# A change to a kernel

A Trainium2 kernel in Tile. Each change is traced through the code before it is run; then its result is given, and at the end why.

## The inputs

From the reference program:

~~~python
D_MODEL = 1024
BATCH = 1
SEQ = 512
DEPTH = 1
N_HEADS = 16
HEAD_DIM = 64
N_KV_GROUPS = 4
HEADS_PER_GROUP = N_HEADS // N_KV_GROUPS
CMP_BLOCK = 32
CMP_STRIDE = 16
CMP_HIDDEN = 256
SEL_BLOCK = 64
N_SELECT = 16
WINDOW = 512
NSA_Q_BLOCK = 64
FORCE = 1e4
CONV_DIM = D_MODEL
CONV_WIDTH = 3
N_MEM = 256
MEM_HEADS = 4
MEM_HEAD_DIM = D_MODEL // MEM_HEADS
REL_BUCKETS = 32
REL_MAX_DIST = 128
D_FF = 2816
EPS = 1e-6
NEG = -1e30
NSA_WIDTH = N_HEADS * HEAD_DIM
KV_WIDTH = N_KV_GROUPS * HEAD_DIM
MEM_WIDTH = MEM_HEADS * MEM_HEAD_DIM
IN_SPLITS = (NSA_WIDTH, 6 * KV_WIDTH, 3 * N_HEADS, 3 * CONV_DIM, MEM_WIDTH, 3 * D_MODEL)
IN_WIDTH = NSA_WIDTH + 6 * KV_WIDTH + 3 * N_HEADS + 3 * CONV_DIM + MEM_WIDTH + 3 * D_MODEL
DEPTH_2 = 2
HEAD_DIM_2 = D_MODEL // N_HEADS
HD = N_HEADS * HEAD_DIM_2
D_FF_2 = ((8 * D_MODEL + 3 * 256 - 1) // (3 * 256)) * 256
PLE_DIM = 256
BLOCK_Q = 128
N_A = DEPTH_2 // 2
N_B = DEPTH_2 - N_A
_drawn_inputs = setup_inputs
def setup_inputs(seed=0):
    out = dict(first_inputs(seed))
    for name, value in second_inputs(seed + 1).items():
        if name != "x":
            out[name + "_2"] = value
    return out
def setup_inputs(seed=0):
    import zlib
    import numpy as np
    out = dict(_drawn_inputs(seed))
    spreads = {}
    factors = {'q_norm_g': 8.0,
     'k_norm_g': 8.0,
     'cmp_pe_k': 8.0,
     'cmp_pe_v': 4.69,
     'conv_b': 5.753,
     'mem_norm_g': 8.0,
     'mem_q_norm_g': 8.0,
     'mem_k_norm_g': 8.0,
     'ffn2_norm_g': 3.076,
     'attn_norm_g_2': 3.402,
     'shared_norm_g_2': 4.027,
     'shared_b_f_2': 5.988,
     'shared_k_norm_g_2': 8.0,
     'fox_q_norm_g_2': 8.0,
     'ple_norm_g_2': 46.756,
     'ffn_norm_g_2': 4.469}
    for name, (base, spread) in spreads.items():
        noise = np.random.default_rng([zlib.crc32(name.encode()), seed]).standard_normal(out[name].shape)
        drawn = base * np.exp(spread * noise) if base else spread * noise
        out[name] = __import__('jax').numpy.asarray(drawn.astype(out[name].dtype))
    for name, factor in factors.items():
        out[name] = (out[name] * factor).astype(out[name].dtype)
    return out
~~~

## The kernel

This version passes the check below. Parts that the changes do not touch are left out, as marked.

~~~python
import math
from contextlib import ExitStack
import numpy as np
import concourse.bass as bass
import concourse.tile as tile
from concourse import mybir
F32 = mybir.dt.float32
F32R = mybir.dt.float32r
BF16 = mybir.dt.bfloat16
AF = mybir.ActivationFunctionType
ALU = mybir.AluOpType
AX = mybir.AxisListType.X
P = 128
S = 512
D = 1024
KC = D // P
NT = S // P
FF = 2816
FC = FF // P
HD = 64
EPS = 1e-6
NEG = -1e30
CH = 1024
NM = 256
LV = 1040
LU = 384
EDGE = 24
def _stat(w):
    k, n = w.shape
    return w.reshape(k // P, P, n // P, P).transpose(2, 1, 0, 3)
def _mov(w):
    k, n = w.shape
    return w.reshape(2, 4, P, n // 256, 256).transpose(3, 0, 2, 1, 4)
def _padcols(w, n):
    return np.pad(w, ((0, 0), (0, n - w.shape[1])))
def _pcol(v):
    return v.reshape(-1, P).T
def _rep(v, n):
    return np.tile(v, n).reshape(-1, 1)
_COLS = [
# ... lines 41 to 45 left out
_OFF = {}
# ... lines 47 to 50 left out
NCOLS = _n
NSQ = 5
# ... lines 53 to 71 left out
def _pack(i):
# ... lines 73 to 94 left out
    a["w_c2"] = np.stack([np.tile(i[f"cmp_w2_{t}"][0].reshape(2, P, 64).transpose(1, 0, 2), (1, 1, 2)) for t in "kv"])
# ... lines 96 to 132 left out
class Net:
    def __init__(self, ctx, tc, a, out):
# ... lines 135 to 137 left out
        self.jobs, self.steps, self.pinned = None, 0, False
        self.tags = self.TAGS = ("d", "s", "t", "o")
        self.edge = ctx.enter_context(tc.tile_pool(name="edge", bufs=1, side="right"))
        self.edge.tile([P, EDGE], F32, name="edge", tag="edge")
        self.sb = ctx.enter_context(tc.tile_pool(name="sb", bufs=1))
        self.wp = ctx.enter_context(tc.tile_pool(name="wp", bufs=3))
        self.ps = ctx.enter_context(tc.tile_pool(name="ps", bufs=2, space=bass.MemoryType.PSUM))
        self.dr = ctx.enter_context(tc.tile_pool(name="dr", bufs=1, space=bass.MemoryType.DRAM))
    def t(self, pool, cols, tag, bufs=None, dt=F32, parts=P):
        self.uid += 1
        w = cols if pool is self.ps else -(-cols // 128) * 128 if dt == BF16 else -(-cols // 64) * 64
        x = pool.tile([parts, w], dt, name=f"{tag}_{self.uid}", tag=tag, bufs=bufs)
        return x if w == cols else x[:, :cols]
    def bank(self, tag):
        return self.t(self.ps, S, tag)
    def mm(self, out, lhs, rhs, **kw):
        i = self.nc.tensor.matmul(out, lhs, rhs, **kw)
        if self.pinned:
            self.tc.keep_in_program_order(i)
    def tr(self, out, src):
        i = self.nc.tensor.transpose(out, src, self.ident)
        if self.pinned:
            self.tc.keep_in_program_order(i)
    def dbank(self):
        self.turn += 1
        return self.bank(self.tags[self.turn % len(self.tags)])
    def split(self, h, lo, src, scale=None, on="act", lon="dve"):
        nc = self.nc
        if on == "act":
            nc.scalar.activation(h, src, AF.Copy, scale=1.0 if scale is None else scale)
        elif on == "pool":
            nc.gpsimd.tensor_scalar(h, src, 1.0 if scale is None else scale, 1.0, op0=ALU.mult, op1=ALU.mult)
        elif scale is None:
            nc.vector.tensor_copy(h, src)
        else:
            nc.vector.tensor_scalar(h, src, scale, None, op0=ALU.mult)
        hb = h.bitcast(F32)
        eng = nc.vector if lon == "dve" else nc.gpsimd
        if scale is None:
            eng.tensor_tensor(lo, src, hb, op=ALU.subtract)
        else:
            nc.vector.scalar_tensor_tensor(lo, src, scale, hb, op0=ALU.mult, op1=ALU.subtract)
    def weights(self, src, cols=CH, gain=None):
        nc = self.nc
        raw = self.t(self.wp, CH, "raw")
# ... lines 183 to 190 left out
        return h, lo
    def mm3(self, out, lh, ll, rh, rl, first, last):
        mm = self.mm
        mm(out, lh, rh, start=first, stop=False)
        mm(out, lh, rl, start=False, stop=False)
        mm(out, ll, rh, start=False, stop=last)
    def dense(self, ps, src, acts, gain=None, n=S, first=None):
        k = len(acts)
        for k0 in range(0, k, 8):
            k1 = min(k, k0 + 8)
            h, lo = first or self.weights(src[:, k0:k1].rearrange("p k n -> p (k n)"), (k1 - k0) * P, gain)
            for c in range(k0, k1):
                w = slice((c - k0) * P, (c - k0 + 1) * P)
                self.mm3(ps[:, :n], h[:, w], lo[:, w], acts[c][0][:, :n], acts[c][1][:, :n], c == 0, c == k - 1)
        self.finish()
    def dense_tok(self, src, acts, tiles, evac, gain=None):
# ... lines 207 to 217 left out
    def job(self, src, acts, post, gain=None, ahead=None):
        k = len(acts)
        def fetch():
            return self.weights(src.rearrange("p k n -> p (k n)"), k * P, gain), ahead and ahead()
        def steps(got):
            (h, lo), more = got
            ps = self.dbank()
# ... lines 225 to 232 left out
    def job_tok(self, src, acts, tiles, evac, gain=None):
        def fetch():
            return [self.weights(src[h].rearrange("p k n -> p (k n)"), CH, None if gain is None else gain[:, 4 * h : 4 * h + 4])
                    for h in range(2)]
        def steps(ws):
            for i in range(tiles):
                ps = self.dbank()
# ... lines 240 to 249 left out
    def begin(self, jobs):
        def run():
            got = jobs[0][0]()
            for n, (_, steps) in enumerate(jobs):
                now, got = got, jobs[n + 1][0]() if n + 1 < len(jobs) else None
                yield from steps(now)
        self.jobs, self.steps = run(), 0
    def feed(self, n):
        for _ in range(n):
            if self.jobs is None:
                return
            try:
                next(self.jobs)
                self.steps += 1
            except StopIteration:
                self.jobs = None
    def pace(self, upto):
        self.feed(max(0, int(upto) - self.steps))
    def log_exp_tables(self):
        self.tc.keep_in_program_order(self.nc.scalar.preload_act_table_set("natural_log_exp_and_others"))
    def rstd(self, out, ss, n, rows=P):
        nc = self.nc
        r = self.t(self.sb, S, "nrr")[:rows, :n]
        t = self.t(self.sb, S, "nrq", 2)[:rows, :n]
        nc.scalar.activation(r, ss, AF.Ln, bias=self.eps[:rows])
        nc.scalar.activation(r, r, AF.Exp, scale=-0.5)
        nc.vector.scalar_tensor_tensor(t, r, -0.5, r, op0=ALU.mult, op1=ALU.mult)
        nc.vector.scalar_tensor_tensor(t, ss, EPS, t, op0=ALU.add, op1=ALU.mult)
        nc.vector.scalar_tensor_tensor(out, t, 1.5, r, op0=ALU.add, op1=ALU.mult)
    def col(self, name):
        o, w = _OFF[name]
        return self.cols[:, o : o + w]
    def fold(self, xs, gname, acts, rB, n=S):
        acc = self.t(self.sb, S, "nra")[:, :n]
        for c in range(KC):
            self.fold_one(xs[c], gname, c, acts, acc, n)
        self.fold_end(acc, rB, n)
    def fold_one(self, x, gname, c, acts, acc, n=S):
        nc = self.nc
        g = None if gname is None else self.col(gname)[:, c : c + 1]
        self.split(acts[c][0][:, :n], acts[c][1][:, :n], x, g)
        if c == 0:
            nc.scalar.activation(acc, x, AF.Square)
        else:
            sq = self.t(self.sb, S, "nrq", 2)[:, :n]
            nc.scalar.activation(sq, x, AF.Square)
            nc.vector.tensor_tensor(acc, acc, sq, op=ALU.add)
    def fold_end(self, acc, rB, n=S):
        nc = self.nc
        def due():
            ss = self.bank("s")[:, :n]
            nc.tensor.matmul(ss, self.ones_d, acc, start=True, stop=True)
            self.rstd(rB, ss, n)
        self.due.append(due)
    def finish(self, todo=None):
        todo = self.due if todo is None else todo
        while todo:
            todo.pop(0)()
    def head_stats(self, tiles, sel, group, n=S, pool=None, tag="s", fill=0):
        nc = self.nc
        ss = self.bank(tag)[:16, :n]
        parts = []
        for k in range(len(tiles) + 1):
            if k < len(tiles):
                sq = self.t(self.sb, S, "nra")[:, :n]
                sh = self.t(self.sb, S, "nrq", 2, F32R)[:, :n]
                sl = self.t(self.sb, S, ("nrv", "nrr")[k % 2], dt=F32R)[:, :n]
                nc.scalar.activation(sq, tiles[k], AF.Square)
                self.split(sh, sl, sq)
                parts.append((sh, sl))
            if fill and k == 0:
                continue
            for j in ([k - 1] if fill else [k] if k < len(tiles) else []):
                self.feed(fill)
                r = 2 * j if group == 1 else j // 2
                for z, y in enumerate(parts[j]):
                    self.mm(ss, sel[:, 16 - r : 32 - r], y, start=j == 0 and z == 0, stop=j == len(tiles) - 1 and z == 1)
        r = self.t(self.sb, S, "nra")[:16, :n]
        self.rstd(r, ss, n, rows=16)
        rh, rl = (z[:, :n] for z in self.pair(pool or self.sb, "hr"))
        for z in (rh, rl):
            nc.gpsimd.memset(z.bitcast(F32), 0.0)
        self.split(rh[:16], rl[:16], r, on="dve")
        return rh, rl
    def head_norm(self, x, k, group, stats, gcol, n=S, tag="s"):
        nc = self.nc
        rh, rl = stats
        if group == 1:
            sel = self.sel_r[:, k * P : (k + 1) * P]
        else:
            sel = self.ident_r[:, k // 2 : k // 2 + 1].to_broadcast([P, P])
        b = self.bank(tag)[:, :n]
        self.mm(b, sel, rh, start=True, stop=False)
        self.mm(b, sel, rl, start=False, stop=True)
        nc.vector.scalar_tensor_tensor(x, x, gcol, b, op0=ALU.mult, op1=ALU.mult)
    def halves(self, pool, x, scale):
        h, lo = self.pair(pool, "hv", bufs=self.hv)
        self.split(h, lo, x, scale)
        return h, lo
    def stacked(self, pool, x, tag, scale=None, bufs=None):
        nc = self.nc
        h, lo = self.halves(pool, x, scale)
        out = []
        for b in range(2):
            z = self.t(pool, S, f"{tag}s{b}", bufs, F32R)
            own, other = slice(64 * b, 64 * b + 64), slice(64 - 64 * b, 128 - 64 * b)
            nc.sync.dma_start(z[own].bitcast(F32), h[own].bitcast(F32))
            nc.sync.dma_start(z[other].bitcast(F32), lo[own].bitcast(F32))
            out.append(z)
        return out
    def zeroed(self, pool, tag, bufs=1):
        out = []
        for k in range(bufs):
            zs = [self.t(pool, S, f"{tag}l{k}{b}", dt=F32R) for b in range(2)]
            for b, z in enumerate(zs):
                self.nc.gpsimd.memset(z[64 - 64 * b : 128 - 64 * b].bitcast(F32), 0.0)
            out.append(zs)
        return out
    def doubled(self, pool, x, tag, los, scale=None, bufs=None):
        nc = self.nc
        h, lo = self.halves(pool, x, scale)
        out = []
        for b in range(2):
            z = self.t(pool, S, f"{tag}d{b}", bufs, F32R)
            own, other = slice(64 * b, 64 * b + 64), slice(64 - 64 * b, 128 - 64 * b)
            nc.sync.dma_start(z[own].bitcast(F32), h[own].bitcast(F32))
            nc.sync.dma_start(z[other].bitcast(F32), h[own].bitcast(F32))
            nc.sync.dma_start(los[b][own].bitcast(F32), lo[own].bitcast(F32))
            out.append((z, los[b]))
        return out
    def scores(self, out, b, st, dbl, sc, dc, swap, first, last):
        mm = self.mm
        x, (y, lo) = st[b], dbl[b]
        if swap:
            mm(out, y[:, dc], x[:, sc], start=first, stop=False)
            mm(out, lo[:, dc], x[:, sc], start=False, stop=last)
        else:
            mm(out, x[:, sc], y[:, dc], start=first, stop=False)
            mm(out, x[:, sc], lo[:, dc], start=False, stop=last)
    def fold_halves(self, po, dst, half):
        h = slice(64 * half, 64 * half + 64)
        self.nc.scalar.activation(dst[h], po[64:], AF.Copy)
        self.nc.vector.tensor_tensor(dst[h], po[:64], dst[h], op=ALU.add)
    def pair(self, pool, tag, cols=S, bufs=None):
        return self.t(pool, cols, tag + "h", bufs, F32R), self.t(pool, cols, tag + "l", bufs, F32R)
    def pool(self, name, side="left"):
        return self.tc.tile_pool(name=name, bufs=1, side=side, reuse_waits="tile")
    def load_x(self, pool):
        xs = []
        for c in range(KC):
            x = self.t(pool, S, f"x{c}")
            self.nc.sync.dma_start(x, self.xd[c * P : (c + 1) * P, :])
            xs.append(x)
        return xs
    def store_x(self, xs):
        for c in range(KC):
            self.nc.sync.dma_start(self.xd[c * P : (c + 1) * P, :], xs[c])
    def ffn(self, name, xs, half, gname):
# ... lines 408 to 410 left out
        with self.pool("ff" + name, "right") as pool:
            u = []
            for j in range(FC):
                pa, pb = self.dbank(), self.dbank()
                self.dense(pa, wi[j, 0], self.h)
                self.dense(pb, wi[j, 1], self.h)
                ta = self.t(pool, S, "ta", 2)
                nc.vector.tensor_tensor(ta, pa, self.rB, op=ALU.mult)
                nc.scalar.activation(ta, ta, AF.Silu)
                nc.vector.tensor_tensor(ta, pb, ta, op=ALU.mult)
                hl = self.pair(pool, f"u{j}")
                self.split(hl[0], hl[1], ta)
                u.append(hl)
            acc = self.t(self.sb, S, "nra")
            for n in range(KC):
                ps = self.dbank()
                self.dense(ps, wo[n], u)
                t = self.t(pool, S, "ta", 2)
                nc.vector.scalar_tensor_tensor(t, ps, half, self.rB, op0=ALU.mult, op1=ALU.mult)
                nc.vector.tensor_tensor(xs[n], xs[n], t, op=ALU.add)
                self.fold_one(xs[n], gname, n, self.h, acc)
            self.fold_end(acc, self.rB)
    def ple(self, l, xs, last):
        nc, tc = self.nc, self.tc
        with self.pool(f"ple{l}", "right") as pool:
            pT = []
            for c in range(2):
                raw = self.t(pool, S, "praw", 2)
                nc.sync.dma_start(raw, self.a[f"pT{l}"][c * P : (c + 1) * P, :])
                hl = self.pair(pool, f"pt{c}")
                self.split(hl[0], hl[1], raw)
                pT.append(hl)
            for n in range(KC):
                pp, pg = self.dbank(), self.dbank()
                self.dense(pg, self.a[f"w_pg{l}"][n], self.h)
                self.dense(pp, self.a[f"w_pp{l}"][n], pT)
                g = self.t(pool, S, "pg", 2)
                nc.vector.tensor_tensor(g, pg, self.rB, op=ALU.mult)
                nc.scalar.activation(g, g, AF.Tanh, scale=0.5)
                nc.vector.scalar_tensor_tensor(g, g, 1.0, pp, op0=ALU.add, op1=ALU.mult)
                nc.vector.scalar_tensor_tensor(xs[n], g, 0.5, xs[n], op0=ALU.mult, op1=ALU.add)
                if last:
                    nc.sync.dma_start(self.out[n * P : (n + 1) * P, :], xs[n])
    def setup(self):
        nc, tc = self.nc, self.tc
        sb = self.sb
        self.log_exp_tables()
        self.cols = self.t(sb, NCOLS, "cols")
        nc.sync.dma_start(self.cols, self.a["cols"])
        self.ones_d = self.t(sb, P, "onesd")
        nc.vector.memset(self.ones_d, 1.0 / D)
        self.eps = self.t(sb, 1, "eps")
        nc.vector.memset(self.eps, EPS)
        self.h = [self.pair(sb, f"h{c}") for c in range(KC)]
        self.rB = self.t(sb, S, "rB")
        dram = lambda name, *shape: self.dr.tile(list(shape), F32, name=name)
        self.xd, self.cmd, self.od = dram("xd", D, S), dram("cmd", D, S), dram("od", D, S)
        self.kmd, self.vmd = dram("kmd", D, NM), dram("vmd", 2, P, D)
        self.fd = dram("fd", 16, S)
        self.lv, self.lu = dram("lv", 16, 8, LV), dram("lu", 16, 32, LU)
    def constants(self):
        nc, sb = self.nc, self.sb
        idn = self.t(sb, P, "idn")
        nc.sync.dma_start(idn, self.a["sq"][:, 0])
        self.ident = idn
        ir = self.t(sb, 3 * P, "ir", dt=F32R)
        self.ident_r, self.ntri_r, self.none_r = (ir[:, k * P : (k + 1) * P] for k in range(3))
        self.sel_r = self.t(sb, 4 * P, "selr", dt=F32R)
        bf = self.t(sb, 3 * P, "bfc", dt=BF16)
        zero = self.t(sb, 2, "zb", dt=BF16)
        nc.vector.memset(zero, 0.0)
        self.zero_b = zero[:, :1].to_broadcast([P, S])
        self.ident_b, self.mask_sb, self.mask_fx = (bf[:, k * P : (k + 1) * P] for k in range(3))
        sq = self.t(sb, S, "nrq", 2)
        nc.sync.dma_start(sq.rearrange("p (a b) -> p a b", b=P), self.a["sq"][:, 1:])
        nc.vector.tensor_copy(self.ident_r, idn)
        nc.vector.tensor_copy(self.ntri_r, sq[:, P : 2 * P])
        nc.vector.tensor_scalar(self.none_r, sq[:, :P], -1.0, None, op0=ALU.mult)
        nc.vector.tensor_copy(self.sel_r.rearrange("p (k c) -> p k c", c=64), idn[:, :8].unsqueeze(2).to_broadcast([P, 8, 64]))
        nc.vector.tensor_copy(self.ident_b, idn)
        sr = self.t(sb, 64, "sr", dt=F32R)
        self.sel64, self.sel256 = sr[:, :32], sr[:, 32:]
        nc.vector.tensor_copy(sr, self.cols[:, _OFF["sel64"][0] : _OFF["sel64"][0] + 64])
        nc.vector.tensor_copy(bf[:, P:], sq[:, 2 * P :])
    def rel_lines(self, pool):
        nc = self.nc
        oh = self.t(pool, LV + LU, "oh", 1, parts=33)
        nc.sync.dma_start(oh, self.a["oh"])
        rb = self.t(pool, 16, "relb", 1, parts=33)
        nc.sync.dma_start(rb, self.a["relb"])
        ln = self.t(pool, LV + LU, "ln", 1, parts=16)
        for c0 in range(0, LV + LU, S):
            n = min(S, LV + LU - c0)
            ps = self.bank("t")[:16, :n]
            nc.tensor.matmul(ps, rb, oh[:, c0 : c0 + n], start=True, stop=True)
            nc.vector.tensor_scalar(ln[:, c0 : c0 + n], ps, -1.0, None, op0=ALU.mult)
        nc.scalar.dma_start(self.lv, ln[:, :LV].unsqueeze(1).to_broadcast([16, 8, LV]))
        nc.scalar.dma_start(self.lu, ln[:, LV:].unsqueeze(1).to_broadcast([16, 32, LU]))
    def transpose_rows(self, dst, src, n=S):
        nc = self.nc
        ps = self.bank("t")
        for i in range(n // P):
            self.tr(ps[:, i * P : (i + 1) * P], src[:, i * P : (i + 1) * P])
        nc.vector.tensor_copy(dst, ps.rearrange("p (i c) -> p i c", c=P)[:, : n // P, 0])
    def softmax_rows(self, pool, src, n, bias, st, i, tag, bufs):
        nc = self.nc
        m, stat = st[:, NT + i : NT + i + 1], st[:, i : i + 1]
        p = self.t(pool, n, tag, bufs)
        if bias is None:
            nc.vector.tensor_reduce(m, src, axis=AX, op=ALU.min)
            nc.scalar.activation(p, src, AF.Exp, bias=m, scale=-1.0, accum_out=stat)
        else:
            nc.vector.tensor_tensor_reduce(
                out=p, in0=src, in1=bias, op0=ALU.add, op1=ALU.min, scale=1.0, scalar=3e38, accum_out=m)
            nc.scalar.activation(p, p, AF.Exp, bias=m, scale=-1.0, accum_out=stat)
        return p
    def mem_kv(self):
# ... lines 528 to 560 left out
                def evac(i, ps, cb=cb):
                    c = slice(cb * 256, cb * 256 + 256)
                    v = self.t(pool, 256, "vm", 4)
                    nc.scalar.activation(v, ps[:, :256], AF.Copy, scale=rt[:, i : i + 1])
                    nc.sync.dma_start(self.vmd[i, :, c], v)
# ... lines 566 to 645 left out
    def conv(self, n, pool):
        nc = self.nc
        v = {}
        def gate_in(pc):
            v["u"] = u = self.t(pool, S, "cv", 4)
            nc.vector.tensor_tensor(u, pc, self.rB, op=ALU.mult)
            nc.gpsimd.tensor_tensor(u, u, self.rB, op=ALU.mult)
        def taps(px):
            u = v["u"]
            nc.vector.tensor_tensor(u, px, u, op=ALU.mult)
            v["y"] = y = self.t(pool, S, "cv", 4)
            w = [self.col(f"cw{j}")[:, n : n + 1] for j in range(3)]
            nc.scalar.activation(y, u, AF.Identity, bias=self.col("cb")[:, n : n + 1], scale=w[2])
            nc.vector.scalar_tensor_tensor(y[:, 1:], u[:, : S - 1], w[1], y[:, 1:], op0=ALU.mult, op1=ALU.add)
            nc.vector.scalar_tensor_tensor(y[:, 2:], u[:, : S - 2], w[0], y[:, 2:], op0=ALU.mult, op1=ALU.add)
            nc.gpsimd.tensor_tensor(y, y, self.rB, op=ALU.mult)
        def gate_out(pb):
            nc.vector.tensor_tensor(v["y"], pb, v["y"], op=ALU.mult)
        def merged(pg):
            y = v["y"]
            cm = self.t(pool, S, "cv", 4)
# ... lines 667 to 694 left out
        ph = self.bank("o")[:, :256]
# ... lines 696 to 724 left out
        nc.scalar.activation(e, ph, AF.Tanh, scale=0.5)
        nc.vector.tensor_scalar(e, e, 0.5, 0.5, op0=ALU.mult, op1=ALU.add)
        nc.vector.tensor_tensor(hid, ph, e, op=ALU.mult)
# ... lines 728 to 731 left out
    def compress_keys(self, pool, xs):
# ... lines 733 to 741 left out
        nc.vector.tensor_copy(kx, pk)
        st = self.head_stats([kx], self.sel64, 1, P)
        self.head_norm(kx, 0, 1, st, self.col("kg"), P)
        self.kcn = self.pair(pool, "kcn", P)
        self.split(self.kcn[0], self.kcn[1], kx)
    def compress_values(self, pool, xs):
        nc = self.nc
        pt, (w2h, w2l) = yield from self.compress_flat(pool, "v", xs)
        pv = self.bank("s")[:, :256]
        for g in range(4):
            hh, hl = self.pair(pool, "pc1", 256)
            hv, lv = (z.rearrange("p (c r k) -> p c r k", c=2, r=4) for z in (hh, hl))
            for c in range(2):
                s = pt[:, c * P + 32 * g : c * P + 32 * g + 32].unsqueeze(1).to_broadcast([P, 4, 32])
                nc.vector.tensor_copy(hv[:, c], s)
                nc.vector.tensor_tensor(lv[:, c], s, hv[:, c].bitcast(F32), op=ALU.subtract)
# ... lines 758 to 761 left out
        self.vc = []
        for r in range(4):
            rr = slice(32 * r, 32 * r + 32)
            vc = self.t(pool, S, f"vc{r}", dt=F32R)
            nc.gpsimd.memset(vc.bitcast(F32), 0.0)
            vv = vc.rearrange("p (g z d) -> p g z d", z=2, d=64)
            self.split(vv[rr, :, 0], vv[rr, :, 1], pv[rr].rearrange("p (g d) -> p g d", d=64))
            self.vc.append(vc)
    PT0 = (0, 512, 1024, 896)
    def unit_scores(self, pool, b, q, k, bias, mask=None):
        st = self.t(pool, 2 * NT, "st", 4)
        pr = []
        both = self.bank("s")
        for tiles in ((0, 1), (2,), (3,)):
            if tiles == (3,):
                self.feed(2)
            sc = {i: both[:, 256 * i : 256 * i + 256] if i < 2 else self.bank("s") for i in tiles}
            for i in tiles:
                w = max((i + 1) * P, 256)
                qi = slice(i * P, (i + 1) * P)
                self.scores(sc[i][:, :w], b, q, k, qi, slice(0, w), False, True, mask is None)
                if mask is not None:
                    self.mm(sc[i][:, qi], self.ident_b, mask, start=False, stop=True)
            for i in tiles:
                n = (i + 1) * P
                pr.append(self.softmax_rows(pool, sc[i][:, :n], n, bias(n), st, i, f"pr{i}", 2))
        return pr, st[:, :NT]
    def unit_scale(self, pr, st):
        for i in range(NT):
            self.nc.gpsimd.tensor_scalar(pr[i], pr[i], st[:, i : i + 1], 1.0, op0=ALU.mult, op1=ALU.mult)
    def unit_turn(self, pool, pr):
        ph, pl = self.pair(pool, "pt", 1280, 1)
        for tiles, c0, n in (((0,), 0, 512), ((1, 3), 512, 512), ((2,), 1024, 256)):
            tp = self.bank("s" if tiles == (2,) else "t")
            for j in tiles:
                for i in range(j, NT):
                    d = self.PT0[j] - c0 + (i - j) * P
                    self.tr(tp[:, d : d + P], pr[i][:, j * P : (j + 1) * P])
            self.split(ph[:, c0 : c0 + n], pl[:, c0 : c0 + n], tp[:, :n])
        return ph, pl
    def unit_out(self, po, v, pt, first, last):
        ph, pl = pt
        for j in (0, 1, 3, 2):
            n = S - j * P
            c = slice(self.PT0[j], self.PT0[j] + n)
            self.mm(po[:, j * P :], v(j), pl[:, c], start=first and j == 0, stop=False)
            self.mm(po[:, j * P :], v(j), ph[:, c], start=False, stop=last and j == 2)
    def nsa(self):
        nc, tc = self.nc, self.tc
        self.hv = 1
        with self.pool("nsa", "right") as pool:
            self.tags = ("d",)
            comp = self.compress(pool)
            next(comp)
            rT = self.t(pool, NT, "rT")
            self.transpose_rows(rT, self.rB)
            V = self.t(pool, NT * 1024, "V", dt=F32R).rearrange("p (i g z d) -> p i g z d", g=8, z=2, d=64)
            def values(cb):
                def evac(i, ps):
                    g = slice(4 * cb, 4 * cb + 4)
                    self.split(V[:, i, g, 0], V[:, i, g, 1], ps[:, :256].rearrange("p (g d) -> p g d", d=64), rT[:, i : i + 1])
                return self.job_tok(self.a["w_v"][cb], self.h, NT, evac)
            G = self.t(pool, NT * 48, "G").rearrange("p (i c) -> p i c", c=48)
            def gates(pg):
                gt = self.t(pool, S, "cv", 4)
                nc.vector.tensor_tensor(gt, pg, self.rB, op=ALU.mult)
# ... lines 828 to 838 left out
            def key(j):
                def post(ps):
                    k = self.t(pool, S, f"kx{j}") if j % 2 else self.t(pool, S, "pr3", 2)
                    nc.vector.tensor_tensor(k, ps, self.rB, op=ALU.mult)
                    ks.append(k)
                return self.job(self.a["w_kv"][4 + j], self.h, post)
            los = [self.zeroed(pool, f"k{br}")[0] for br in range(2)]
            def keys(a, br):
                return self.doubled(pool, ks[2 * br + a], f"k{br}", los[br])
            raw = {0: [], 1: []}
            def query(a, r):
                def post(ps):
                    q = self.t(pool, S, f"qx{r}")
                    nc.vector.tensor_tensor(q, ps, self.rB, op=ALU.mult)
                    raw[a].append(q)
                return self.job(self.a["w_q"][4 * a + r], self.h, post)
            qn = {}
            def normed(a, r, st):
                self.head_norm(raw[a][r], r, 1, st, self.col("qg"))
                qn[a, r] = self.stacked(pool, raw[a][r], f"q{(4 * a + r) % 5}", -0.125)
# ... lines 859 to 879 left out
            kn = [keys(0, br) for br in range(2)]
            st = self.head_stats(raw[0], self.sel64, 1, tag="o", fill=2)
            next(comp)
            self.feed(8)
            next(comp)
            for r in range(4):
                normed(0, r, st)
                self.feed(2)
            next(comp, None)
            self.feed(8)
            pc = {}
            cmps = [self.nsa_cmp(pool, 0, b, [qn[0, r] for r in range(4)], kc, G, pc, ("cp", "on")[b]) for b in range(2)]
            for n in (6, 10):
                for b in range(2):
                    next(cmps[b])
                self.feed(n)
            for b in range(2):
                next(cmps[b], None)
            self.pace(126)
            self.pinned = True
            base = self.steps
            tb = self.nsa_bias(pool, 0)
            rows = None
            for u in range(33):
                upto = base + (total - 6 - base) * (u + 1) / 32
                a, r, b, br = u // 16, u // 4 % 4, u // 2 % 2, u % 2
                hd = 4 * (2 * a + b) + r
                if u < 32:
                    pr, st = self.unit_scores(pool, b, qn[a, r], kn[br], lambda n: tb[:, S - n :])
                    nc.vector.reciprocal(st, st)
                    nc.vector.tensor_tensor(st, st, G[:, :, 16 * (br + 1) + hd], op=ALU.mult)
                    self.unit_scale(pr, st)
                    if br == 1 and u < 31:
                        n = u + 1
                        tb = self.nsa_bias(pool, 4 * (2 * (n // 16) + n // 2 % 2) + n // 4 % 4)
                self.feed(3)
                if rows:
                    pt = self.unit_turn(pool, rows[0])
                    self.feed(1)
                if u == 9:
                    qst = self.head_stats(raw[1], self.sel64, 1, tag="o", fill=1)
                elif 10 <= u <= 13:
                    normed(1, u - 10, qst)
                elif u == 14:
                    cmp0 = self.nsa_cmp(pool, 1, 0, [qn[1, k] for k in range(4)], kc, G, pc)
                    next(cmp0)
                    kn[0] = keys(1, 0)
                elif u == 15:
                    next(cmp0)
                    kn[1] = keys(1, 1)
                elif u == 16:
                    next(cmp0, None)
                    cmp1 = self.nsa_cmp(pool, 1, 1, [qn[1, k] for k in range(4)], kc, G, pc)
                    next(cmp1)
                elif 17 <= u <= 18:
                    next(cmp1, None)
                self.pace(max(upto, self.steps + 2))
                if rows:
                    self.nsa_out(pool, V, pc, pt, *rows[1:])
                rows = (pr, a, r, b, br)
            self.feed(999)
            self.pinned = False
    def nsa_out(self, pool, V, pc, pt, a, r, b, br):
        g = 2 * a + b
        hd = 4 * g + r
        if br == 0:
            self.po = self.bank("o")
            vc = self.vc[r][:, g * P : (g + 1) * P]
            self.mm(self.po, vc, pc[a, b][0], start=True, stop=False)
            self.mm(self.po, vc, pc[a, b][1], start=False, stop=False)
        self.unit_out(self.po, lambda j: V[:, j, 4 * br + g].rearrange("p z d -> p (z d)"), pt, False, br == 1)
        if br == 1:
            o = self.t(pool, S, "on", 1)
            self.fold_halves(self.po, o, hd % 2)
            h = slice(64 * (hd % 2), 64 * (hd % 2) + 64)
            self.nc.sync.dma_start(self.od[64 * hd : 64 * hd + 64, :], o[h])
    def nsa_cmp(self, pool, a, b, qn, kc, G, pc, tag="cp"):
        nc = self.nc
        g = 2 * a + b
        h = slice(64 * b, 64 * b + 64)
        for z, y, w in ((kc[b], self.kcn[0], slice(0, P)), (kc[2 + b], self.kcn[1], h)):
            zz = z[w, :32]
            dst = bass.AP(zz.tensor, zz.offset, [list(zz.ap[0]), [P + 32, 4], [1, 32]])
            n = zz.shape[0]
            nc.vector.tensor_copy(dst, y[w, 32 * g : 32 * g + 32].bitcast(F32).unsqueeze(1).to_broadcast([n, 4, 32]))
        cb = self.t(pool, S, tag, 1)
        for r in range(4):
            for c in range(0, 32, 8):
                src = bass.AP(self.lv.tensor, self.lv.offset + (4 * g + r) * 8 * LV + 497 - 16 * c, [[LV - 16, 8], [1, S]])
                nc.sync.dma_start(cb[32 * r + c : 32 * r + c + 8, :], src)
        sc = self.bank("s")
        for r in range(4):
            self.scores(sc, b, qn[r], list(zip(kc[:2], kc[2:])), slice(0, S), slice(r * P, (r + 1) * P), True, r == 0, r == 3)
        nc.vector.tensor_tensor(cb, sc, cb, op=ALU.add)
        yield
        tp = self.bank("t")
        for i in range(NT):
            self.tr(tp[:, i * P : (i + 1) * P], cb[:, i * P : (i + 1) * P])
        mz = self.t(pool, 32, "cm", 2)
        m, z = mz[:, :16], mz[:, 16:]
        rows = tp.rearrange("p (k c) -> p k c", c=32)
        nc.vector.tensor_reduce(m, rows, axis=AX, op=ALU.min)
        pv = cb.rearrange("p (k c) -> p k c", c=32)
        nc.vector.tensor_tensor(pv, rows, m.unsqueeze(2).to_broadcast([P, 16, 32]), op=ALU.subtract)
        nc.scalar.activation(cb, cb, AF.Exp, scale=-1.0)
        nc.vector.tensor_reduce(z, pv, axis=AX, op=ALU.add)
        nc.vector.reciprocal(z, z)
        zv = z.rearrange("p (i r) -> p i r", r=4)
        nc.vector.tensor_tensor(zv, zv, G[:, :, 4 * g : 4 * g + 4], op=ALU.mult)
        nc.gpsimd.tensor_tensor(pv, pv, z.unsqueeze(2).to_broadcast([P, 16, 32]), op=ALU.mult)
        yield
        tq = self.bank("t")
        for i in range(NT):
            self.tr(tq[:, i * P : (i + 1) * P], cb[:, i * P : (i + 1) * P])
        pc[a, b] = self.pair(pool, f"pc{b}")
        self.split(pc[a, b][0], pc[a, b][1], tq)
    def nsa_bias(self, pool, hd):
        nc = self.nc
        tb = self.t(pool, S, "tb", 2)
        for q in range(0, P, 32):
            src = bass.AP(self.lu.tensor, self.lu.offset + hd * 32 * LU + 127 - q, [[LU - 1, 32], [1, 256]])
            nc.sync.dma_start(tb[q : q + 32, 256:], src)
        src = bass.AP(self.lv.tensor, self.lv.offset + hd * 8 * LV + LV - 256, [[0, P], [1, 256]])
        nc.sync.dma_start(tb[:, :256], src)
        return tb
# ... lines 1005 to 1041 left out
    def values(self, pool, w, rT, V, u, gain=None, bufs=2):
        def evac(i, ps):
            if i == 0:
                V[u] = self.t(pool, NT * S, "V", bufs, F32R).rearrange("p (i g z d) -> p i g z d", g=4, z=2, d=64)
            z = V[u]
            self.split(z[:, i, :, 0], z[:, i, :, 1], ps[:, :256].rearrange("p (g d) -> p g d", d=64), rT[:, i : i + 1])
        return self.job_tok(w, self.h, NT, evac, gain)
    def run_job(self, job):
        for _ in job[1](job[0]()):
            pass
    def stick(self):
# ... lines 1053 to 1055 left out
        with self.pool("sbk", "left") as pool:
            self.tags = self.TAGS
            m, V, rT = [], {}, self.t(pool, NT, "rT")
            los = self.zeroed(pool, "q", 2)
            def lead(t):
                qk = []
                for w in ("w_sq", "w_sk"):
                    ps = self.dbank()
                    self.dense(ps, self.a[w][t], self.h)
                    x = self.t(pool, S, "qk", 2)
                    nc.vector.tensor_tensor(x, ps, self.rB, op=ALU.mult)
                    qk.append(x)
                if t == 0:
                    self.transpose_rows(rT, self.rB)
                if t % 2 == 0:
                    self.run_job(self.values(pool, self.a["w_sv"][t // 2], rT, V, t // 2))
                return self.doubled(pool, qk[0], "q", los[t % 2], 0.125, 2), self.stacked(pool, qk[1], "k", None, 2)
            ahead = [lead(0)]
            self.tags = ("d",)
            for t in range(KC):
                if t + 1 < KC:
                    ahead.append(lead(t + 1))
                q, k = ahead.pop(0)
                o = self.t(pool, S, "on", 2)
                self.stick_heads(pool, q, k, [V[t // 2][:, :, 2 * (t % 2) + b] for b in range(2)], o)
                if t == 6:
                    self.project(pool, self.a["w_so"], m[:4], 0, None, "qk")
                hl = self.pair(pool, f"m{t % 6}")
                self.split(hl[0], hl[1], o)
                m.append(hl)
            self.tags = self.TAGS
            self.project(pool, self.a["w_so"], m[4:], 4, "g_ff0", "qk")
    def stick_heads(self, pool, q, k, V, o):
        nc = self.nc
        mm = nc.tensor.matmul
        sps = {}
        po = [self.bank("o") for b in range(2)]
        for b in range(2):
            mm(po[b], self.ident_b, self.zero_b, start=True, stop=False)
        for j in range(NT - 1, -1, -1):
            for b in range(2):
                self.stick_unit(pool, j, b, q, k, V[b], po[b], sps)
        for b in range(2):
            self.fold_halves(po[b], o, b)
    def stick_unit(self, pool, j, b, q, k, V, po, sps):
        nc = self.nc
        mm = nc.tensor.matmul
        n = S - j * P
        w = max(n, 256)
        off = w - n
        z = self.bank("st"[b])[:, :w]
        self.scores(z, b, k, q, slice(j * P, (j + 1) * P), slice(S - w, S), False, True, False)
        mm(z[:, off : off + P], self.ident_b, self.mask_sb, start=False, stop=True)
        zz = z[:, off:]
        e = self.t(pool, S, "e", 4)[:, :n]
        nc.scalar.activation(e, zz, AF.Abs)
        nc.scalar.activation(e, e, AF.Exp, scale=-1.0)
        nc.scalar.activation(e, e, AF.Ln, bias=1.0)
        nc.vector.scalar_tensor_tensor(e, zz, 0.0, e, op0=ALU.max, op1=ALU.add)
        sh, sl = self.pair(pool, f"sp{j}" if j else "w", w, 3 if j else 4)
        if off:
            for y in (sh, sl):
                nc.gpsimd.memset(y[:, :off].bitcast(F32), 0.0)
        self.split(sh[:, off:], sl[:, off:], e, on="dve")
        sps[j, b] = (sh, sl, w)
        for jj in range(NT - 1, j, -1):
            yh, yl, wj = sps[jj, b]
            for y in (yh, yl):
                mm(z[:, w - wj :], self.none_r, y, start=False, stop=False, skip_group_check=True)
        mm(z, self.ntri_r, sh, start=False, stop=False, skip_group_check=True)
        mm(z, self.ntri_r, sl, start=False, stop=True, skip_group_check=True)
        nc.scalar.activation(e, zz, AF.Exp)
        ph, pl = (y[:, :w] for y in self.pair(pool, "w", S, 4)) if j else (sh, sl)
        if off:
            for y in (ph, pl):
                nc.gpsimd.memset(y[:, :off].bitcast(F32), 0.0)
        self.split(ph[:, off:], pl[:, off:], e, on="dve")
        v = V[:, j].rearrange("p z d -> p (z d)")
        mm(po[:, S - w :], v, pl, start=False, stop=False)
        mm(po[:, S - w :], v, ph, start=False, stop=j == 0)
    def forget(self):
        nc, tc = self.nc, self.tc
        gs, ga = self.col("g_sh"), self.col("g_at1")
        self.log_exp_tables()
        with self.pool("fox", "left") as pool:
            self.tags = self.TAGS
            m, V, rT = [], {}, self.t(pool, NT, "rT")
            los = self.zeroed(pool, "k", 2)
            xs = {}
            def lead(u):
                xs[u] = []
                def post(ps):
                    x = self.t(pool, S, "x", 5)
                    nc.vector.tensor_tensor(x, ps, self.rB, op=ALU.mult)
                    xs[u].append(x)
                jobs = []
                for t in (2 * u, 2 * u + 1):
                    jobs += [self.job(self.a["w_fk"][t], self.h, post, gs), self.job(self.a["w_fq"][t], self.h, post, ga)]
                return jobs + [self.values(pool, self.a["w_fv"][u], rT, V, u, gs)]
            def norm(t, st):
                z = 2 * (t % 2)
                for j, gc in ((z, "fkg"), (z + 1, "fqg")):
                    self.head_norm(xs[t // 2][j], j, 1, st, self.col(gc))
                return (self.doubled(pool, xs[t // 2][z], "k", los[t % 2], None, 2),
                        self.stacked(pool, xs[t // 2][z + 1], "q", -0.125, 2))
            def half(n):
                c = slice(n * P, (n + 1) * P)
                def fetch():
                    x = self.t(pool, S, "px", 2)
                    nc.sync.dma_start(x, self.xd[c, :])
                    return x
                def post(ps, x):
                    nc.vector.tensor_tensor(x, ps, x, op=ALU.add)
                    nc.sync.dma_start(self.xd[c, :], x)
                return self.job(self.a["w_fo"][n][:, :4], m, post, None, fetch)
            for t in range(KC):
                m.append(self.pair(pool, f"m{t}"))
            m, later = m[:4], m[4:]
            jobs = lead(0) + lead(1) + lead(2) + lead(3) + [half(n) for n in range(KC)]
            self.begin(jobs)
            self.feed(16)
            ps = self.dbank()
            self.dense(ps, self.a["w_ff"][0], self.h, gs)
            y, e = self.t(self.sb, S, "nrv")[:16], self.t(self.sb, S, "nrr")[:16]
            nc.vector.tensor_tensor(y, ps[:16], self.rB[:16], op=ALU.mult)
            nc.vector.tensor_scalar(y, y, self.col("bf")[:16], None, op0=ALU.add)
            nc.scalar.activation(e, y, AF.Abs)
            nc.scalar.activation(e, e, AF.Exp, scale=-1.0)
            nc.scalar.activation(e, e, AF.Ln, bias=1.0)
            nc.vector.scalar_tensor_tensor(y, y, 0.0, e, op0=ALU.min, op1=ALU.subtract)
            on = self.t(self.sb, S, "nrq", 2)[:16]
            nc.vector.memset(on, 1.0)
            nc.vector.tensor_tensor_scan(e, on, y, 0.0, op0=ALU.mult, op1=ALU.add)
            nc.sync.dma_start(self.fd, e)
            self.transpose_rows(rT, self.rB)
            self.feed(16)
            self.tags = ("d",)
            self.pinned = True
            st = self.head_stats(xs[0], self.sel64, 1, pool=pool, tag="o", fill=3)
            self.feed(9)
            kq = {0: norm(0, st)}
            self.feed(4)
            kq[1] = norm(1, st)
            self.feed(8)
            base = self.steps
            rows = None
            fb = self.forget_bias(pool, 0)
            for u in range(17):
                t, b = u // 2, u % 2
                upto = base + (176 - base) * (u + 1) / 10 if u < 10 else 176 + 46 * (u - 9) / 7
                if u < 16:
                    pr, st = self.unit_scores(pool, b, kq[t][1], kq[t][0], lambda n: fb[:, :n], self.mask_fx)
                    nc.vector.reciprocal(st, st)
                    self.unit_scale(pr, st)
                    if u < 15:
                        fb = self.forget_bias(pool, u + 1)
                self.feed(4)
                if rows:
                    pt = self.unit_turn(pool, rows[0])
                    self.feed(1)
                if u % 4 == 1 and u < 13:
                    self.pace(48 * (u // 4 + 1) + 32)
                    hst = self.head_stats(xs[u // 4 + 1], self.sel64, 1, pool=pool, tag="o", fill=2)
                elif u % 4 in (2, 3) and u < 12:
                    n = 2 * (u // 4) + u % 4
                    kq[n] = norm(n, hst)
                self.pace(max(upto, self.steps + 2))
                if rows:
                    self.forget_out(pool, m + later, V, pt, *rows[1:])
                rows = (pr, t, b)
            self.feed(999)
            self.pinned = False
            self.tags = self.TAGS
            self.project(pool, self.a["w_fo"], later, 4, "g_ff1", "x", 5)
    def forget_out(self, pool, m, V, pt, t, b):
        po = self.bank("o")
        self.unit_out(po, lambda j: V[t // 2][:, j, 2 * (t % 2) + b].rearrange("p z d -> p (z d)"), pt, True, True)
        if b == 0:
            self.on = self.t(pool, S, "on", 2)
        self.fold_halves(po, self.on, b)
        if b == 1:
            self.split(m[t][0], m[t][1], self.on)
    def forget_bias(self, pool, hd):
        fb = self.t(pool, S, "fb", 2)
        self.nc.sync.dma_start(fb, bass.AP(self.fd.tensor, self.fd.offset + hd * S, [[0, P], [1, S]]))
        return fb
    def run(self):
        nc, tc = self.nc, self.tc
        self.setup()
        with self.pool("x1") as xp:
            self.mem_kv()
            xs = []
            for c in range(KC):
                x = self.t(xp, S, f"x{c}")
                nc.sync.dma_start(x, self.a["xT"][c * P : (c + 1) * P, :])
                xs.append(x)
            self.fold(xs, "g_ffn1", self.h, self.rB)
            self.ffn("f1", xs, 0.5, "g_mix")
            self.store_x(xs)
# ... lines 1255 to 1273 left out
def build(nc, arrays):
    aps = {n: nc.dram_tensor(f"in_{n}_dram", v.shape, F32, kind="ExternalInput").ap() for n, v in arrays.items()}
    out = nc.dram_tensor("out_0_dram", (D, S), F32, kind="ExternalOutput").ap()
    with tile.TileContext(nc) as tc, ExitStack() as ctx:
        Net(ctx, tc, aps, out).run()
def kernel(**inputs):
    import concourse.bacc as bacc
    from concourse.bass_utils import run_bass_kernel_spmd
    arrays = _pack({n: np.asarray(v) for n, v in inputs.items()})
    nc = bacc.Bacc("TRN2", target_bir_lowering=False, num_devices=1, dynamic_dma_scratch_size=1024)
    build(nc, arrays)
    r = run_bass_kernel_spmd(nc, [{f"in_{n}_dram": v for n, v in arrays.items()}], core_ids=[0])
    return np.ascontiguousarray(r.results[0]["out_0_dram"].T).reshape(1, S, D)
~~~

## The check

Each version is built for the chip and then run in the instruction-level simulator with its race detector on. The run must end, and the outputs must be finite and agree with the reference within bounds. A version can fail by a data race, a semaphore race, a deadlock, NaN or inf, wrong values, a read of memory that it has not written, or a refusal by the build. The simulator fills memory that was never written with NaN and refuses most reads of bytes that still belong to an earlier tile. Tile gives a tile its slot at its first write; tiles of one tag take their slots in the order in which the code first writes them, while other ready work may be reordered; a deadlock over slots is found when the kernel is built. The race detector takes semaphore waits and drains, with what follows from them, as order. Queue order serves between TensorE's matmuls and transposes, except in the row-tile case below; on another engine it does not order a compute instruction's write after an earlier compute instruction's read, whatever the distance. It also counts as data races, when nothing orders them, two engines on one PSUM bank and 32-partition quadrant, reads included; two matmuls from different row tiles of one tiling mode into one bank and quadrant; and two Pool instructions in which different Q7 cores both read or both write the same 16 partitions, the cores being counted from each operand's start partition. A wait on an engine's compute instruction covers its earlier compute instructions. Most reads of SBUF or PSUM bytes last written under another tensor's name are refused, padding included.

## Change 1, to the kernel above

~~~diff
--- before.py
+++ after.py
@@ -326,21 +326,18 @@
                     self.mm(ss, sel[:, 16 - r : 32 - r], y, start=j == 0 and z == 0, stop=j == len(tiles) - 1 and z == 1)
         r = self.t(self.sb, S, "nra")[:16, :n]
         self.rstd(r, ss, n, rows=16)
-        rh, rl = (z[:, :n] for z in self.pair(pool or self.sb, "hr"))
-        for z in (rh, rl):
-            nc.gpsimd.memset(z.bitcast(F32), 0.0)
-        self.split(rh[:16], rl[:16], r, on="dve")
-        return rh, rl
+        both = self.t(pool or self.sb, S, "hr", dt=F32R)[:, :n]
+        nc.gpsimd.memset(both.bitcast(F32), 0.0)
+        self.split(both[:16], both[32:48], r, on="dve")
+        return both
     def head_norm(self, x, k, group, stats, gcol, n=S, tag="s"):
         nc = self.nc
-        rh, rl = stats
         if group == 1:
             sel = self.sel_r[:, k * P : (k + 1) * P]
         else:
-            sel = self.ident_r[:, k // 2 : k // 2 + 1].to_broadcast([P, P])
+            sel = self.sel_r[:, 64 * (k // 2) : 64 * (k // 2) + 1].to_broadcast([P, P])
         b = self.bank(tag)[:, :n]
-        self.mm(b, sel, rh, start=True, stop=False)
-        self.mm(b, sel, rl, start=False, stop=True)
+        self.mm(b, sel, stats, start=True, stop=True)
         nc.vector.scalar_tensor_tensor(x, x, gcol, b, op0=ALU.mult, op1=ALU.mult)
     def halves(self, pool, x, scale):
         h, lo = self.pair(pool, "hv", bufs=self.hv)
@@ -440,13 +437,20 @@
                 hl = self.pair(pool, f"pt{c}")
                 self.split(hl[0], hl[1], raw)
                 pT.append(hl)
-            for n in range(KC):
-                pp, pg = self.dbank(), self.dbank()
-                self.dense(pg, self.a[f"w_pg{l}"][n], self.h)
+            gs = []
+            for n in range(KC + 3):
+                if n < KC:
+                    pg = self.dbank()
+                    self.dense(pg, self.a[f"w_pg{l}"][n], self.h)
+                    g = self.t(pool, S, "pg", 5)
+                    nc.vector.tensor_tensor(g, pg, self.rB, op=ALU.mult)
+                    nc.scalar.activation(g, g, AF.Tanh, scale=0.5)
+                    gs.append(g)
+                n -= 3
+                if n < 0:
+                    continue
+                pp, g = self.dbank(), gs[n]
                 self.dense(pp, self.a[f"w_pp{l}"][n], pT)
-                g = self.t(pool, S, "pg", 2)
-                nc.vector.tensor_tensor(g, pg, self.rB, op=ALU.mult)
-                nc.scalar.activation(g, g, AF.Tanh, scale=0.5)
                 nc.vector.scalar_tensor_tensor(g, g, 1.0, pp, op0=ALU.add, op1=ALU.mult)
                 nc.vector.scalar_tensor_tensor(xs[n], g, 0.5, xs[n], op0=ALU.mult, op1=ALU.add)
                 if last:
@@ -477,16 +481,15 @@
         self.ident_r, self.ntri_r, self.none_r = (ir[:, k * P : (k + 1) * P] for k in range(3))
         self.sel_r = self.t(sb, 4 * P, "selr", dt=F32R)
         bf = self.t(sb, 3 * P, "bfc", dt=BF16)
-        zero = self.t(sb, 2, "zb", dt=BF16)
-        nc.vector.memset(zero, 0.0)
-        self.zero_b = zero[:, :1].to_broadcast([P, S])
         self.ident_b, self.mask_sb, self.mask_fx = (bf[:, k * P : (k + 1) * P] for k in range(3))
         sq = self.t(sb, S, "nrq", 2)
         nc.sync.dma_start(sq.rearrange("p (a b) -> p a b", b=P), self.a["sq"][:, 1:])
         nc.vector.tensor_copy(self.ident_r, idn)
         nc.vector.tensor_copy(self.ntri_r, sq[:, P : 2 * P])
         nc.vector.tensor_scalar(self.none_r, sq[:, :P], -1.0, None, op0=ALU.mult)
-        nc.vector.tensor_copy(self.sel_r.rearrange("p (k c) -> p k c", c=64), idn[:, :8].unsqueeze(2).to_broadcast([P, 8, 64]))
+        two = self.t(sb, 8, "nra")
+        nc.vector.tensor_tensor(two, idn[:, :8], idn[:, 32:40], op=ALU.add)
+        nc.vector.tensor_copy(self.sel_r.rearrange("p (k c) -> p k c", c=64), two.unsqueeze(2).to_broadcast([P, 8, 64]))
         nc.vector.tensor_copy(self.ident_b, idn)
         sr = self.t(sb, 64, "sr", dt=F32R)
         self.sel64, self.sel256 = sr[:, :32], sr[:, 32:]
@@ -774,7 +777,7 @@
         both = self.bank("s")
         for tiles in ((0, 1), (2,), (3,)):
             if tiles == (3,):
-                self.feed(2)
+                self.feed(2 if mask is None else 3)
             sc = {i: both[:, 256 * i : 256 * i + 256] if i < 2 else self.bank("s") for i in tiles}
             for i in tiles:
                 w = max((i + 1) * P, 256)
@@ -917,10 +920,12 @@
                     pt = self.unit_turn(pool, rows[0])
                     self.feed(1)
                 if u == 9:
-                    qst = self.head_stats(raw[1], self.sel64, 1, tag="o", fill=1)
+                    qst = self.head_stats(raw[1], self.sel64, 1, tag="o", fill=2)
                 elif 10 <= u <= 13:
                     normed(1, u - 10, qst)
-                elif u == 14:
+                elif 14 <= u <= 18:
+                    self.feed(2)
+                if u == 14:
                     cmp0 = self.nsa_cmp(pool, 1, 0, [qn[1, k] for k in range(4)], kc, G, pc)
                     next(cmp0)
                     kn[0] = keys(1, 0)
@@ -1090,8 +1095,6 @@
         mm = nc.tensor.matmul
         sps = {}
         po = [self.bank("o") for b in range(2)]
-        for b in range(2):
-            mm(po[b], self.ident_b, self.zero_b, start=True, stop=False)
         for j in range(NT - 1, -1, -1):
             for b in range(2):
                 self.stick_unit(pool, j, b, q, k, V[b], po[b], sps)
@@ -1131,8 +1134,8 @@
                 nc.gpsimd.memset(y[:, :off].bitcast(F32), 0.0)
         self.split(ph[:, off:], pl[:, off:], e, on="dve")
         v = V[:, j].rearrange("p z d -> p (z d)")
-        mm(po[:, S - w :], v, pl, start=False, stop=False)
-        mm(po[:, S - w :], v, ph, start=False, stop=j == 0)
+        mm(po[:, S - w :], v, pl, start=j == NT - 1, stop=False, skip_group_check=True)
+        mm(po[:, S - w :], v, ph, start=False, stop=j == 0, skip_group_check=True)
     def forget(self):
         nc, tc = self.nc, self.tc
         gs, ga = self.col("g_sh"), self.col("g_at1")
@@ -1156,6 +1159,7 @@
                 z = 2 * (t % 2)
                 for j, gc in ((z, "fkg"), (z + 1, "fqg")):
                     self.head_norm(xs[t // 2][j], j, 1, st, self.col(gc))
+                    self.feed(2)
                 return (self.doubled(pool, xs[t // 2][z], "k", los[t % 2], None, 2),
                         self.stacked(pool, xs[t // 2][z + 1], "q", -0.125, 2))
             def half(n):
~~~

### Trace

1. The diff, hunk by hunk.
- `head_stats`: the pair "hrh"/"hrl" becomes one F32R tile "hr", with the high part on partitions 0-15 and the low part on 32-47. `head_norm` issues one matmul with `sel_r`.
- `ple`: gate matmuls run three trips ahead of `pp`; tag "pg" goes from 2 to 5 slots.
- `constants`: `zero_b` goes; `two` (tag "nra") feeds `sel_r`.
- `unit_scores`: `feed(3)` instead of 2 when a mask is given (only `forget` passes one).
- `nsa`: `fill=2` at u = 9, and `feed(2)` for u = 14 to 18.
- `stick_heads`/`stick_unit`: the zero matmul goes; `start=j == NT - 1` replaces it.
- `forget`'s `norm`: `feed(2)` after each `head_norm`.

2. Packed statistics. Does the selector still pick head 2k and 2k+1? `two` column c is `idn[:, c] + idn[:, 32 + c]`, with ones in rows c and 32+c. `sel_r` repeats each column 64 times, so the slice for k holds columns 2k and 2k+1, and the matmul gives high + low. For the other group, column `64 * (k // 2)` is `two[:, k//2]`; k up to 7 gives 3. All other rows of `both` are zero from the memset over `[:, :n]`. In the subtract, both inputs start in quadrant 0 and only the output starts at 32; two SBUF inputs in one quadrant is what the Trainium skill asks of VectorE. The values hold.

3. `two` under "nra". All 128 partitions of the eight columns are written before the copy reads them. The call site of `constants` is left out, so whether a `fold` accumulator is pending there cannot be seen; nothing rests on it.

4. `ple`. For n = 0..2 only gates run; at n = 3 the first `pp` is for index 0. Live "pg" tiles number four at n = 3 (0 to 3), below five slots. The first `dense` still ends in `finish()`, so `rB` is traced before the first multiply. The last trip, n = 10, handles index 7. `self.h` is not rewritten inside. The growth is 3 x 2 KiB in a small pool. This closes.

5. `stick_unit`. At j = 3, n = 128, w = 256: `po[:, 256:]` with start. The Trainium skill says such a matmul clears the written bits of the whole 2 KiB bank on the quadrants written, here all four. j = 2 adds on columns 256-511; j = 1 has w = 384, so 128-255 have clear bits and are overwritten; j = 0 does the same for 0-127. The padded columns of `ph`, `pl` are memset. Each `po` has its own bank. The sums are right without the zero matmul.

6. `nsa`. `V`, `G` and the `kx` tiles there are allocated once, and the two compression passes are still driven at u = 14 to 18 by the `if`/`elif` chain, whose branches remain in order. The job list is in left-out lines; no printed line shows a recycled slot that the extra feeds cross.

7. `forget` steps. How long is a lead? `pace(48 * (u // 4 + 1) + 32)` stands before `head_stats` on the next lead's four x tiles, and `feed(16)` twice stands before `xs[0]`. So a lead is 48 steps: four `job`s of 8 and `values` with 16. The bodies of `job` and `job_tok` are partly left out; 16 steps over `tiles` = 4 gives four steps per tile, each beginning with `ps = self.dbank()`. The end agrees: 4 x 48 + 8 x 4 = 224 against the last pace of 222.

8. Count with the change. 16 + 16 = 32; `head_stats` with `fill=3` adds 12: 44; `feed(9)`: 53; `norm(0)` adds 4: 57; `feed(4)`: 61; `norm(1)`: 65; `feed(8)`: base = 73 (65 before the change).
- u = 0: +3 +4 = 80; pace to 83.
- u = 1: 90, 91 after the turn, `head_stats` +8 = 99, pace to 101.
- u = 2: 109, `norm(2)` 113, pace 115.
- u = 3: 123, `norm(3)` 127, pace 129.
- u = 4: `unit_scores` 132, `feed(4)` 136, after the turn 137, pace 139; only then `forget_out` for u = 3.

9. Tag "x", 5 slots. Does the feed inside `norm(2)` cross one? Step 112 evacuates x9, which needs x4's slot, and the `doubled` that last reads x4 is traced after it. Those reads are ACT and DVE work with no pinned matmul in between, so they can be scheduled first. This is no cycle. x10 at 120 needs x5, and x11 at 128 needs x6, both read by then.

10. Tag "V", 2 slots. Lead 2's `values` occupies steps 129 to 144. At its first evacuation, `if i == 0: V[u] = self.t(pool, NT * S, "V", bufs, ...)`, V[2] must take V[0]'s slot. V[0] is read by `forget_out` for t = 0 and 1, units u = 0 to 3; the last of these is traced at the end of iteration 4, after step 139. Tile 0 of `values` fills its bank at steps 129-132 and tile 1 at 133-136. Both evacuations write V[2], so both wait for V[0].

11. Do the matmuls get stuck too? `self.tags = ("d",)` and the "ps" pool has 2 slots per tag. Tile 2 at step 137 needs a third "d" bank, held until tile 0's evacuation. `self.pinned = True`, so `mm` calls `keep_in_program_order`: the step-137 matmul comes before the `unit_out` matmuls of u = 3, which go through `self.mm`. The chain closes: the step-137 matmul waits for a "d" bank, that for V[2]'s slot, that for V[0]'s release, that for `unit_out` of u = 3, and that for the step-137 matmul in program order.

12. Did the old count avoid this? Old: base 65; u = 0: 76; u = 1: 91, then 93; u = 2: 100, 102; u = 3: 109, 111; u = 4: 118, 120. There `forget_out` for u = 3 came at 120, before step 129. So the extra four steps per `norm` and one per unit move lead 2's values across V[0]'s last use.

13. Halves read `m[:4]` from step 193 on. The changed pace reaches that only after iteration 8, where m[3] is written, is in question; it would come later than step 137 in any case.

14. Weighing. The arithmetic edits hold. The slot cycle over "V" and "d" in `forget` at iteration 4 follows from the printed feeds; its one inferred link is four steps per values tile. Such a slot deadlock is found when the kernel is built, so it would come before any numeric result. The forecast is a deadlock.

Verdict before the run: it deadlocks (chance of passing: 9 in 100).

### Result

The version deadlocked.

~~~text
DeadlockException: Deadlock detected!
Tile px_3756_20475 (needed by I-20476, InstDMACopy from kernel.py::1169) is waiting for a slot of tag 'px' of pool 'fox' (bufs=2); all of that tag's slots are held by px_3704_20184, px_3744_20418.
Tile nrq_3637_19885 (needed by I-19888, InstActivation from kernel.py::167) is waiting for a slot of tag 'nrq' of pool 'sb' (bufs=2); all of that tag's slots are held by nrq_3631_19865, nrq_3634_19871.
Tile hr_3797_20632 (needed by I-20633, InstMemset from kernel.py::330) is waiting for a slot of tag 'hr' of pool 'fox' (bufs=1); all of that tag's slots are held by hr_3650_19938.
Tile wh_3621_19828 (needed by I-19830, InstActivation from kernel.py::167) is waiting for a slot of tag 'wh' of pool 'wp' (bufs=3); all of that tag's slots are held by wh_3564_19506, wh_3567_19513, wh_3587_19596.
Tile nra_3639_19898 (needed by I-19901, InstActivation from kernel.py::317) is waiting for a slot of tag 'nra' of pool 'sb' (bufs=1); all of that tag's slots are held by nra_3636_19884.
Tile V_3598_19658 (needed by I-19659, InstActivation from kernel.py::167) is waiting for a slot of tag 'V' of pool 'fox' (bufs=2); all of that tag's slots are held by V_3409_18696, V_3483_19093.
Tile fb_3662_20004 (needed by I-20005, InstDMACopy from kernel.py::1244) is waiting for a slot of tag 'fb' of pool 'fox' (bufs=2); all of that tag's slots are held by fb_3601_19673, fb_3619_19809.
Tile raw_3675_20067 (needed by I-20068, InstDMACopy from kernel.py::183) is waiting for a slot of tag 'raw' of pool 'wp' (bufs=3); all of that tag's slots are held by raw_3620_19825, raw_3643_19909, raw_3663_20006.
Tile d_3608_19723 (needed by I-19724, InstMatmult from kernel.py::154) is waiting for a slot of tag 'd' of pool 'ps' (bufs=2); all of that tag's slots are held by d_3589_19600, d_3602_19675.
If the tiles on a line above must be live at the same time, raise bufs= for their tag or give some of them another tag.
  line 1288, in kernel: build(nc, arrays)
[cut]
~~~

## Trying a fix

Steps 10 and 11 found it: V_3598 is V[2], held off by V_3409 and V_3483; d_3608 is tile 2's bank, held off by d_3589 and d_3602. The message is cut. A repair must keep the feeds below V's last reads and each four-unit cycle within 48 steps.

~~~diff
--- before.py
+++ after.py
@@ -1199,7 +1199,5 @@
             self.feed(9)
             kq = {0: norm(0, st)}
-            self.feed(4)
             kq[1] = norm(1, st)
-            self.feed(8)
             base = self.steps
             rows = None
@@ -1224,5 +1222,5 @@
                     n = 2 * (u // 4) + u % 4
                     kq[n] = norm(n, hst)
-                self.pace(max(upto, self.steps + 2))
+                self.pace(upto)
                 if rows:
                     self.forget_out(pool, m + later, V, pt, *rows[1:])
~~~

Base becomes 61. `forget_out` for u = 3 comes at step 120, before V[2]'s values at 129; that for u = 7 at 168, before V[3]'s at 177. The four-unit cycle drops from 56 steps to 48, and halves still begin after iteration 8. The `norm` and mask feeds stay. No tile grows. Left-out job bodies and a numeric or slot fault elsewhere, hidden by the deadlock, remain the risk; passing is likelier than not. Chance of passing: 79 in 100.

The patched version passed the check.

The build no longer deadlocks and the check passes; nothing was run on a chip. The patch cures the fault. It gives up `feed(4)` and `feed(8)` before the loop and the two-step minimum before `forget_out`. Neither hunk was tested alone, and tile 2's bank rests on left-out job bodies. "each four-unit cycle within 48 steps" asks too much, and by step 11's chain reaching step 129 before V's last read need not lock: what counts is whether a pinned step that needs a bank held by the waiting evacuation, such as step 137, is traced before that read.

## Why change 1 failed

The deciding rule comes from the code and the message: a tile can take a recycled slot only after the old tile's last read, and `keep_in_program_order` forbids that read's matmul to pass an earlier one that waits for a bank. The original kernel was protected by its count: iteration 4 ended at 120, before step 129, and iteration 8 at 165, before step 177, where V[3]'s values begin.

On a chip. The build stops while the instructions are being ordered, so no program exists and nothing reaches a chip.

The trace in hindsight. Steps 10 and 11 decided it, on the counts of step 8, which recount exactly.

Step 7's 48-step lead and four steps per values tile were inferred from left-out bodies; the message agrees with them. Step 14 named only the second as inferred. Steps 3 and 6 also rested on left-out lines; the patched version keeps those edits.

Step 13 left a doubt open. Recounted, step 193 falls inside iteration 8 of the failing version, at `self.feed(1)`, before `m[3]` is split, and the pace stops at 195. In the patched version iteration 8 ends at 168, so that crossing is absent there. A half that read `m[3]` before that split would be a read of memory not yet written, not a slot lock; which step from 193 on reads `m[3]` rests on left-out job bodies. The trace also stopped before V[3], whose steps 177 to 192 the same failing count lays ahead of V[1]'s last use.

To carry over. When feeds are added to a paced background job whose matmuls are pinned in program order, recount the step counter at each iteration's end and compare the first step that reallocates each recycled tag with the trace point of the old tile's last reader that is pinned or depends on a pinned matmul. A crossing alone need not lock; it does when a pinned step traced before that matmul waits for something the stalled job holds.
